# A change to a kernel

A Trainium2 kernel in raw Bass. Each change is traced through the code before it is run; then its result is given, and at the end why.

## The inputs

From the reference program:

~~~python
D_MODEL = 1024
BATCH = 1
SEQ = 128
DEPTH = 2
DEC_BATCH = 1
DEC_SEQ = 128
PAST_LEN = 128
GRID_W = 64
BLOCK = 128
WINDOW = 128
ROPE_BASE = 10000.0
A_HEADS = 8
A_KV_HEADS = 2
A_GROUP = A_HEADS // A_KV_HEADS
A_HEAD_DIM = 64
A_SCALE = A_HEAD_DIM ** -0.5
MLA_HEADS = 8
MLA_Q_RANK = 256
MLA_KV_RANK = 128
MLA_NOPE_DIM = 64
MLA_ROPE_DIM = 32
MLA_V_DIM = 64
MLA_SCALE = (MLA_NOPE_DIM + MLA_ROPE_DIM) ** -0.5
A_Q_W = A_HEADS * A_HEAD_DIM
A_KV_W = A_KV_HEADS * A_HEAD_DIM
AB_SPLITS = (A_Q_W, A_Q_W + A_KV_W, A_Q_W + 2 * A_KV_W,
             A_Q_W + 2 * A_KV_W + MLA_Q_RANK,
             A_Q_W + 2 * A_KV_W + MLA_Q_RANK + MLA_KV_RANK)
AB_IN_W = A_Q_W + 2 * A_KV_W + MLA_Q_RANK + MLA_KV_RANK + MLA_ROPE_DIM
AB_OUT_W = A_Q_W + MLA_HEADS * MLA_V_DIM
S5_WIDTH = D_MODEL
S5_GROUP_CH = 16
S5_GROUPS = S5_WIDTH // S5_GROUP_CH
S5_STATE = 64
N_EXPERTS = 64
TOP_K = 6
EXPERT_FF = 128
SHARED_FF = 128
ROUTED_SCALE = 2.5
N_EVEN = (DEPTH + 1) // 2
LN_EPS = 1e-5
~~~

The reference program's inputs, by name, type and shape:

~~~text
x_prompt: float32 [1, 128, 1024]
x_sample: float32 [1, 128, 1024]
c: float32 [1, 1024]
cache_attn_k: float32 [1, 1, 128, 2, 64]
cache_attn_v: float32 [1, 1, 128, 2, 64]
cache_mla_ckv: float32 [1, 1, 128, 128]
cache_mla_krope: float32 [1, 1, 128, 32]
state_ssm: float32 [1, 1, 2, 2, 64, 64]
c_ctx: float32 [1024]
ada_w: float32 [2, 1024, 6144]
ada_b: float32 [2, 6144]
ln_mix_g: float32 [2, 1024]
ln_mix_b: float32 [2, 1024]
ln_ffn_g: float32 [2, 1024]
ln_ffn_b: float32 [2, 1024]
w_in_ab: float32 [1, 1024, 1184]
attn_sink: float32 [1, 8]
mla_q_norm: float32 [1, 256]
mla_kv_norm: float32 [1, 128]
mla_w_uq: float32 [1, 256, 768]
mla_w_ukv: float32 [1, 128, 1024]
w_out_ab: float32 [1, 1024, 1024]
w_in_c: float32 [1, 1024, 1024]
s5_lam_re: float32 [1, 2, 64, 64]
s5_lam_im: float32 [1, 2, 64, 64]
s5_log_dt: float32 [1, 2, 64]
s5_b_re: float32 [1, 2, 64, 64, 16]
s5_b_im: float32 [1, 2, 64, 64, 16]
s5_c_re: float32 [1, 2, 64, 16, 64]
s5_c_im: float32 [1, 2, 64, 16, 64]
s5_d: float32 [1, 1024]
w_out_c: float32 [1, 1024, 2048]
router_w: float32 [2, 1024, 64]
router_bias: float32 [2, 64]
exp_w_gate: float32 [2, 64, 1024, 128]
exp_w_up: float32 [2, 64, 1024, 128]
exp_w_down: float32 [2, 64, 128, 1024]
sh_w_gate: float32 [2, 1024, 128]
sh_w_up: float32 [2, 1024, 128]
sh_w_down: float32 [2, 128, 1024]
~~~

## The kernel

This version passes the check below. Parts that the changes do not touch are left out, as marked.

~~~python
import math
from contextlib import ExitStack
import numpy as np
import concourse.bass as bass
from concourse import mybir
F32 = mybir.dt.float32
F32R = mybir.dt.float32r
U32 = mybir.dt.uint32
ALU = mybir.AluOpType
ACT = mybir.ActivationFunctionType
AX_X = mybir.AxisListType.X
P = 128
D = 1024
KD = D // P
TOK = 128
REQ = 2
# ... lines 17 to 33 left out
RING = 4
SLOT = 3 * KD * FF
SIDE = 8
# ... lines 37 to 42 left out
NAT = G5 // 4
# ... lines 44 to 107 left out
R_TRI = 0
# ... lines 109 to 114 left out
def gate_up_rows(inputs):
    halves = [np.asarray(inputs[k], dtype=np.float32).reshape(DEPTH, NE, P, D) for k in ("exp_w_gate", "exp_w_up")]
    return np.concatenate(halves, axis=3)
def build(nc, t, outs):
# ... lines 119 to 121 left out
    with top:
        def sb(name, shape, dt=F32, scope=top):
            return scope.enter_context(nc.sbuf_tensor(name, shape, dt))
        layer_sems = []
        def sem(name):
            layer_sems.append(nc.alloc_semaphore(name=name))
            return layer_sems[-1]
        def lasting_sem(name):
            return nc.alloc_semaphore(name=name)
        PS = top.enter_context(nc.psum_tensor("PS", [P, 8, 512], F32))
        table = sb("table", [P, T_W])
        ident = table[:, T_ID:T_ID + P]
        X = sb("X", [P, REQ, D])
        G = sb("G", [P, 2, REQ, D])
        COL = sb("COL", [P, 4, REQ, KD])
        eps = sb("eps", [P, 2])
        raw = [sb(f"raw{i}", [P, SLOT]) for i in range(RING)]
        gate_rows = nc.dram_tensor("gate_rows", [DEPTH, NE, REQ * TOK], F32, kind="Internal").ap()
        ada_rows = nc.dram_tensor("ada_rows", [10, REQ, D], F32, kind="Internal").ap()
# ... lines 141 to 155 left out
            links["act"] += 1
            ins.then_inc(act_link, 1)
            act.wait_ge(act_link, links["act"])
        def dve_step(dve, ins):
            links["dve"] += 1
            ins.then_inc(dve_link, 1)
            dve.wait_ge(dve_link, links["dve"])
        def store(eng, out, in_):
# ... lines 164 to 169 stand in the diff
        part_landed = [sem(f"part_slice_landed{j}") for j in range(SIDE)]
        part_bias_landed, part_used = sem("part_bias_landed"), sem("part_slices_used")
        part_ready, part_stored = sem("part_rows_ready"), sem("part_rows_stored")
        PARTS = [(0, 2), (0, 3), (0, 4), (0, 5), (1, 0), (1, 1), (1, 2), (1, 3), (1, 4), (1, 5)]
        def part_slice(sp, w, k, slot, landed):
            l, part = PARTS[w]
            view = t["ada_w"][l].rearrange("(p k) n -> p k n", k=KD)
            sp.dma_start(slot, view[:, k, part * D:(part + 1) * D]).then_inc(landed, 16)
        def part_bias(sp, w, bias, landed):
            l, part = PARTS[w]
            for r in range(REQ):
                sp.dma_start(bias[r:P:32, :], t["ada_b"][l, part * D:(part + 1) * D].rearrange("(q n) -> q n", q=4)).then_inc(landed, 16)
        def part_product(pe, bank, k, slot, col=0, first=0, last=KD - 1):
            for q in range(4):
                mm = pe.matmul(PS[32 * q:32 * q + 32, bank, col:col + 256], cs[:, k, :], slot[:, q * 256:q * 256 + 256],
                               start=(k == first), stop=(k == last), skip_group_check=True)
            return mm
        def part_rows(dve, w, rows, bank, bias, col=0):
            return dve.scalar_tensor_tensor(rows[:, :], PS[:, bank, col:col + 256], 1.0 if PARTS[w][1] in (1, 4) else 0.0, bias[:, :], ALU.add, ALU.add)
        def part_store(sp, w, rows, stored):
            for r in range(REQ):
                sp.dma_start(ada_rows[w, r].rearrange("(q n) -> q n", q=4), rows[r:P:32, :]).then_inc(stored, 16)
        def part_columns(sp, w, landed):
            s = {0: 0, 1: 1, 3: 2, 4: 3}[PARTS[w][1]]
            for r in range(REQ):
                sp.dma_start(COL[:, s, r, :], ada_rows[w, r].rearrange("(p k) -> p k", k=KD)).then_inc(landed, 16)
        def part_gate(sp, w, landed, tile=None):
            tile = G[:, PARTS[w][1] // 3, :, :] if tile is None else tile
            for r in range(REQ):
                sp.dma_start(tile[:, r, :], ada_rows[w, r:r + 1, :].partition_broadcast(P)).then_inc(landed, 16)
        class Modulate:
            def __init__(self, name, s, scope, columns_ready=None, channel=lambda k: slice(k, D, KD), hl=None):
# ... lines 202 to 217 left out
            def scalar(self, act):
                act.wait_ge(*self.columns_ready)
                for k in range(KD):
                    if k % 4 == 0:
                        act.wait_ge(self.turned, k // 4 + 1)
                    act.activation(self.HT[:, k, 0:TOK], PS[:, k // 4, k % 4 * P:k % 4 * P + P], ACT.Identity,
                                   bias=COL[:, self.s, 0, k:k + 1], scale=COL[:, self.s + 1, 0, k:k + 1]).then_inc(self.mod[0], 1)
                act.wait_ge(self.mod[0], KD)
                act.activation(self.h[:, :, 0:TOK], self.HT[:, :, 0:TOK], ACT.Copy).then_inc(self.hi[0], 1)
# ... lines 227 to 245 left out
        class Norm:
            def __init__(self, name, l, ffn, banks, out_ready, scope, g_ap, b_ap, tmp=None, gb=None, gate=None, small=None):
                self.name, self.l, self.ffn, self.banks, self.out_ready = name, l, ffn, banks, out_ready
                self.gb = sb(name + "_gain_bias", [P, 2, D], F32, scope) if gb is None else gb
                self.gate = G[:, ffn, :, :] if gate is None else gate
                self.tmp = sb(name + "_tmp", [P, REQ, D], F32, scope) if tmp is None else tmp
# ... lines 252 to 264 left out
            def vector(self, dve):
# ... lines 266 to 271 left out
                def summed(r):
                    dve_step(dve, dve.scalar_tensor_tensor(self.tmp[:, r, :], X[:, r, :], ALPHA, self.tmp[:, r, :], ALU.mult, ALU.add,
                                                           accum_out=self.st[:, r, 0:1]))
                    dve.tensor_scalar(self.st[:, r, 1:2], self.st[:, r, 0:1], 1.0 / D, None, ALU.mult).then_inc(self.mean, 1)
                    dve.tensor_scalar(self.st[:, r, 2:3], self.st[:, r, 0:1], -1.0 / D, None, ALU.mult).then_inc(self.mean, 1)
# ... lines 277 to 284 left out
                dve.wait_ge(gate_landed[self.l][self.ffn], 32)
# ... lines 286 to 295 left out
            def scalar(self, act):
                act.wait_ge(s_eps, 1)
                act_step(act, act.activation(self.rs[:, 0, 3:4], eps[:, 0:1], ACT.Sqrt))
                for r in range(REQ):
                    act.wait_ge(self.mean, 2 * r + 2)
                    act.activation(PS[:, self.banks[2 * r]:self.banks[2 * r] + 2, :].rearrange("p b n -> p (b n)"), self.tmp[:, r, :], ACT.Square,
                                   bias=self.st[:, r, 2:3], accum_out=self.mv[:, r, 0:1]).then_inc(self.var, 1)
                    act.wait_ge(self.var, r + 1)
                    act.activation(self.rs[:, r, 0:1], self.mv[:, r, 0:1], ACT.Sqrt, bias=eps[:, 0:1], scale=1.0 / D).then_inc(self.std, 1)
        class Project:
            def __init__(self, name, w, width, count, bank, lh, ll, scope, evac):
                self.name, self.width, self.count, self.bank, self.lh, self.ll, self.evac = name, width, count, bank, lh, ll, evac
                self.view = w.rearrange("(p k) n -> p k n", k=KD)
                self.wh = [sb(f"{name}_wh{i}", [P, KD, width], F32R, scope) for i in range(2)]
                self.wl = [sb(f"{name}_wl{i}", [P, KD, width], F32R, scope) for i in range(2)]
                self.landed = [sem(f"{name}_landed{i}") for i in range(RING)]
                self.hi, self.lo = sem(name + "_high"), sem(name + "_low")
                self.mm = sem(name + "_multiplied")
                self.ready = [sem(f"{name}_out{r}") for r in range(REQ)]
            def raw(self, b):
                return raw[b % RING][:, 0:KD * self.width].rearrange("p (k n) -> p k n", k=KD)
            def load(self, sp, b):
                sp.dma_start(self.raw(b), self.view[:, :, b * self.width:(b + 1) * self.width]).then_inc(self.landed[b % RING], 16)
# ... lines 319 to 323 left out
            def sync(self, sp):
                for b in range(RING, self.count):
                    sp.wait_ge(self.lo, b - RING + 1)
                    self.load(sp, b)
            def high(self, act, b):
                act.wait_ge(self.landed[b % RING], 16 * (b // RING + 1))
                wait(act, self.mm, 2 * (b - 1))
                if b == 0 and self.half_hi:
                    act.activation(self.wh[0][:, 0:KD // 2, :], self.raw(0)[:, 0:KD // 2, :], ACT.Copy).then_inc(self.half_hi, 1)
                    act.activation(self.wh[0][:, KD // 2:, :], self.raw(0)[:, KD // 2:, :], ACT.Copy).then_inc(self.hi, 1)
                    return
                act.activation(self.wh[b % 2][:, :, :], self.raw(b), ACT.Copy).then_inc(self.hi, 1)
# ... lines 336 to 347 left out
            def scalar(self, act, first=0):
                for b in range(first, self.count + 1):
                    if b < self.count:
                        self.high(act, b)
                        self.act_between(act, b)
                    if b and self.evac:
                        act.wait_ge(self.mm, 2 * b - 1)
                        self.evac(act, b - 1, 0).then_inc(self.ready[0], 1)
            def vector(self, dve, first=0):
                for b in range(first, self.count + 1):
                    if b < self.count:
                        self.low(dve, b)
                        self.dve_between(dve, b)
                    if b and self.evac:
                        dve.wait_ge(self.mm, 2 * b)
                        self.evac(dve, b - 1, 1).then_inc(self.ready[1], 1)
# ... lines 364 to 392 left out
        class Turn:
            def __init__(self, name, src, oh, ol):
                self.src, self.oh, self.ol = src, oh, ol
                self.turned, self.hi, self.lo = sem(name + "_turned"), sem(name + "_high"), sem(name + "_low")
# ... lines 397 to 403 left out
            def scalar(self, act):
                for q in range(4):
                    act.wait_ge(self.turned, q + 1)
                    act.activation(self.oh[:, q % 2 * 4:q % 2 * 4 + 4, q // 2 * TOK:q // 2 * TOK + TOK],
                                   PS[:, q, :].rearrange("p (k t) -> p k t", k=4), ACT.Copy).then_inc(self.hi, 1)
            def vector(self, dve):
                for q in range(4):
                    dve.wait_ge(self.hi, q + 1)
                    at = (slice(None), slice(q % 2 * 4, q % 2 * 4 + 4), slice(q // 2 * TOK, q // 2 * TOK + TOK))
                    dve.tensor_tensor(self.ol[at], PS[:, q, :].rearrange("p (k t) -> p k t", k=4), self.oh[at].bitcast(F32),
                                      ALU.subtract).then_inc(self.lo, 1)
        class Attend:
            def __init__(self, name, QT, KT, V, dim, scale, sink, merged, at, bufs):
                self.n, self.QT, self.KT, self.V, self.dim, self.scale, self.sink, self.merged, self.at = \
                    name, QT, KT, V, dim, scale, sink, merged, at
                self.Pb, self.PT = bufs
                self.st = sb(name + "_softmax", [P, 8, REQ, H], F32, mix_scope[0])
                self.scores, self.maxed = sem(name + "_scores"), sem(name + "_negmax")
                self.probs, self.tot, self.es = sem(name + "_probs"), sem(name + "_rowsums"), sem(name + "_sink_exp")
                self.pturn, self.pt = sem(name + "_probs_turned"), [sem(f"{name}_probsT{i}") for i in range(2)]
                self.pv, self.done = sem(name + "_values"), sem(name + "_merged")
# ... lines 425 to 493 left out
            def scalar(self, act):
# ... lines 495 to 504 left out
                for c in (0, 2, 4):
                    act.wait_ge(self.pturn, c + 1)
                    bank = [6, 7, 0, 1, 2, 3][c]
                    act.activation(self.PT[:, 4 * c * P:4 * (c + 1) * P], PS[:, bank, :], ACT.Copy).then_inc(self.pt[0], 1)
        mix_scope = [None]
        s5_spilled = lasting_sem("s5_tables_spilled")
        class S5Tables:
            MU, MU_1, MU2, MU_2, MU4, MU_4, MU3, MU_3, LAM, COEF, Q, LAM4, LAM8, LAM3, LAM5, W1 = range(16)
            DT, SINES, BASE, POWERS, MORE, PACKED, TABLES = 1, 5, 3, 4, 6, 7, 1
            def __init__(self, scope, mod, in0):
# ... lines 515 to 532 left out
            def load(self, sp):
                sp.dma_start(self.par[:, :, :], t["s5_par"]).then_inc(self.landed, 16)
                sp.dma_start(self.x0[:, :, :, :].rearrange("p a i q -> p (a i q)"), t["s5_x0"]).then_inc(self.landed, 16)
            def store(self, sp):
                sp.wait_ge(self.made, self.POWERS)
                sp.dma_start(rows_d.rearrange("p a x -> p (a x)"), self.powers).then_inc(s5_spilled, 16)
                sp.wait_ge(self.spill, self.TABLES)
                sp.dma_start(pf_d, self.pack[:, :, :]).then_inc(s5_spilled, 16)
                sp.dma_start(sc_d, self.sc[:, :]).then_inc(s5_spilled, 16)
                sp.wait_ge(s5_spilled, 48)
# ... lines 543 to 622 left out
            def more(self, dve):
# ... lines 624 to 639 left out
            def tables(self, act):
# ... lines 641 to 644 left out
                act.activation(pk[1][:, :, :, 1, :], pk[1][:, :, :, 0, :], ACT.Copy, scale=-1.0).then_inc(act_link, 1)
# ... lines 646 to 661 left out
                act.activation(pk[1][:, :, :, 0, :], pk[1][:, :, :, 1, :], ACT.Copy).then_inc(self.spill, 1)
# ... lines 663 to 691 left out
        def mixer0(project_in, project_out_holder):
            proj, merged = project_in.proj, project_in.merged
            ring, ring_landed = project_in.ring, project_in.ring_landed
            ckv, kcv, krc, norms, sink = project_in.ckv, project_in.kcv, project_in.krc, project_in.norms, project_in.sink
            landed = project_in.inputs_landed
            with ExitStack() as scope:
# ... lines 698 to 708 left out
                w_landed, w_used = [sem(f"mix0_slice_landed{j}") for j in range(RING)], sem("mix0_slices_used")
# ... lines 710 to 712 left out
                def mix0_slice(sp, k):
                    sp.dma_start(raw[k % RING][:, 0:2 * D], w_view[:, k, 0:2 * D]).then_inc(w_landed[k % RING], 16)
                with nc.Block() as block:
                    @block.sync
                    def _(sp):
# ... lines 718 to 727 left out
                        for k in range(RING, KD):
                            sp.wait_ge(w_used, k - RING + 1)
                            mix0_slice(sp, k)
                            if k == RING:
                                sp.wait_ge(b_zero, 2)
                                for r in range(REQ):
                                    sp.dma_start(bias0[r:P:32, :], t["ada_b"][0, 0:2 * D].rearrange("(q n) -> q n", q=4)).then_inc(b_landed, 16)
                        for j in range(RING):
                            sp.wait_ge(w_used, RING + j + 1)
# ... lines 737 to 753 left out
                    def _(pe):
                        pe.wait_ge(cond_ready, 1)
                        for k in range(KD):
                            pe.wait_ge(w_landed[k % RING], 16 * (k // RING + 1))
# ... lines 758 to 773 left out
                    def _(act):
                        act.wait_ge(c_landed, 32)
                        act.wait_ge(c_zero, 1)
                        act.activation(cs[:, :, 0:REQ], craw[:, :, :].rearrange("p r k -> p k r"), ACT.Silu).then_inc(cond_ready, 1)
                        s5.scalar(act)
                        mod.scalar(act)
                        pr.p.act_between = lambda act, b: s5.tables(act) if b == 3 else None
                        pr.p.scalar(act)
                        act.wait_ge(pr.p.ready[0], pr.p.count)
                    @block.vector
                    def _(dve):
                        dve.memset(cs[:, :, :], 0.0).then_inc(c_zero, 1)
                        dve.memset(bias0[:, :], 0.0).then_inc(b_zero, 1)
                        dve.memset(project_in.bias[:, :], 0.0).then_inc(b_zero, 1)
# ... lines 788 to 803 left out
                    def _(pool):
                        s5.gpsimd(pool)
            with ExitStack() as scope:
# ... lines 807 to 809 left out
                QT = sb("QT", [QK, REQ, H, TOK], F32, scope)
                KT = sb("KT", [QK, H, 3, TOK], F32, scope)
# ... lines 812 to 819 left out
                rows, bias, bias_landed = project_in.rows, project_in.bias, project_in.bias_landed
# ... lines 821 to 831 left out
                proj_v = proj
                atA = Attend("attA", QT, lambda h, s, n: KT[0:HD, h // GRP, s:s + n, :],
                             lambda h, s: (proj[:, s, A_V + h // GRP * HD:A_V + (h // GRP + 1) * HD] if s < 2
                                           else kcv[:, 1, h // GRP * HD:(h // GRP + 1) * HD]),
                             HD, SC_A, sink[:, :], merged, 0, (Pb, PT))
                atM = Attend("attM", QT, lambda h, s, n: KT[0:QK, h, s:s + n, :], lambda h, s: VM[:, s, h, :],
                             QK, SC_M, None, merged, H * HD, (Pb, PT))
                def part(pe, w, bank):
                    for k in range(KD):
                        pe.wait_ge(ring_landed[k], 16 * (w + 1))
                        part_product(pe, bank, k, ring[k]).then_inc(r_used, 1)
                def part_out(dve, w, bank):
                    dve.wait_ge(r_used, SIDE * (w + 1))
                    dve.wait_ge(bias_landed, 32 * (w + 1))
                    wait(dve, r_stored, 32 * w)
                    part_rows(dve, w, rows, bank, bias).then_inc(r_ready, 1)
                def part_next(sp, w):
                    for k in range(SIDE):
                        sp.wait_ge(r_used, SIDE * (w - 1) + k + 1)
                        part_slice(sp, w, k, ring[k], ring_landed[k])
                def part_away(sp, w):
                    sp.wait_ge(r_ready, w + 1)
                    part_store(sp, w, rows, r_stored)
                    if w < 2:
                        part_bias(sp, w + 1, bias, bias_landed)
                    sp.wait_ge(r_stored, 32 * (w + 1))
                    if w == 0:
                        part_gate(sp, w, gate_landed[0][0])
                    else:
                        part_columns(sp, w, ffn0_columns)
                for w, at in ((1, atA), (2, atM)):
                    at.pe_between = lambda pe, w=w: part(pe, w, 1)
                    at.pe_resume = lambda pe, w=w: pe.wait_ge(r_ready, w + 1)
                    at.dve_between = lambda dve, w=w: part_out(dve, w, 1)
# ... lines 866 to 879 left out
                def a_copy(eng, q):
# ... lines 881 to 887 left out
                    if q % 2 == 0:
                        eng.activation(dst, src, ACT.Copy).then_inc(a_t[0], 1)
                    else:
                        eng.tensor_copy(dst, src).then_inc(a_t[1], 1)
                def kv_copy(eng, i):
# ... lines 893 to 896 left out
                    if i % 2 == 0:
                        eng.activation(KM[:, i // 2, hs, 0:NOPE], v[:, :, 0:NOPE], ACT.Copy)
                        eng.activation(VM[:, i // 2, hs, :], v[:, :, NOPE:], ACT.Copy).then_inc(kv_e[0], 1)
# ... lines 900 to 903 left out
                def m_copy(eng, q):
# ... lines 905 to 907 left out
                    if q % 2 == 0:
                        eng.activation(dst, src, ACT.Copy).then_inc(m_t[0], 1)
                    else:
                        eng.tensor_copy(dst, src).then_inc(m_t[1], 1)
                with nc.Block() as block:
                    @block.sync
                    def _(sp):
                        store(sp, k_out[0, 0].rearrange("k h d -> k (h d)"), proj[:, 0, A_K:A_V])
                        store(sp, v_out[0, 0].rearrange("k h d -> k (h d)"), proj[:, 0, A_V:A_CQ])
                        store(sp, kr_out[0, 0], proj[:, 0, A_KR:W_AB])
                        part_next(sp, 1)
                        part_away(sp, 0)
                        sp.wait_ge(rmsed, 4)
                        store(sp, ckv_out[0, 0], ckv[:, 0, :])
                        part_next(sp, 2)
                        part_away(sp, 1)
                        for b in range(1, RING):
# ... lines 925 to 931 stand in the diff
                        for r in range(REQ):
                            act.activation(junk[:, 0:RQ], proj[:, r, A_CQ:A_CKV], ACT.Square, accum_out=rms[:, 0, 2 * r:2 * r + 1]).then_inc(sq, 1)
                            act.wait_ge(sq, 2 * r + 1)
                            act.activation(junk[:, 0:RKV], proj[:, r, A_CKV:A_KR], ACT.Square, accum_out=rms[:, 0, 2 * r + 1:2 * r + 2]).then_inc(sq, 1)
                            act.wait_ge(sq, 2 * r + 2)
                        act.wait_ge(msq, 2)
                        act.activation(rms[:, 2, :], rms[:, 1, :], ACT.Sqrt).then_inc(std, 1)
                        for q in (0, 2, 4):
# ... lines 940 to 942 left out
                        for q in range(2):
                            act.wait_ge(c_turn, q + 1)
                            if q == 0:
                                act.activation(cqT[:, :, :, :], PS[:, 6, :].rearrange("p (k r t) -> p k r t", k=2, r=2), ACT.Copy).then_inc(cT, 1)
                            else:
                                act.activation(ckvT[:, :, :], PS[:, 7, 0:3 * TOK].rearrange("p (s t) -> p s t", s=3), ACT.Copy).then_inc(cT, 1)
                        for i in range(4):
                            act.wait_ge(qm_mm, i + 1)
                            act.activation(QM[:, i // 2, i % 2 * 4:i % 2 * 4 + 4, :], PS[:, i, 0:4 * QK].rearrange("p (h d) -> p h d", h=4),
                                           ACT.Copy).then_inc(qm, 1)
# ... lines 953 to 958 left out
                    @block.vector
                    def _(dve):
                        rotate(dve, proj[:, 1, 0:A_V].rearrange("p (h d) -> p h d", d=HD), H + KV, HD // 4, table[:, T_RA:T_RM]).then_inc(roped, 1)
                        part_out(dve, 0, 7)
                        dve.wait_ge(roped, 1)
                        rotate(dve, proj[:, 1, A_KR:W_AB].unsqueeze(1), 1, ROPE // 4, table[:, T_RM:T_IO]).then_inc(kr_roped, 1)
# ... lines 965 to 970 left out
                        for r in range(REQ):
                            dve.scalar_tensor_tensor(cq[:, r, :], proj[:, r, A_CQ:A_CKV], rms[:, 0, 2 * r:2 * r + 1], norms[:, 0:RQ],
                                                     ALU.mult, ALU.mult).then_inc(rmsed, 1)
                            dve.scalar_tensor_tensor(ckv[:, r, :], proj[:, r, A_CKV:A_KR], rms[:, 0, 2 * r + 1:2 * r + 2], norms[:, RQ:],
                                                     ALU.mult, ALU.mult).then_inc(rmsed, 1)
                        dve.wait_ge(kr_roped, 1)
                        for s in range(3):
                            src = krc[:, :] if s == 2 else proj[:, s, A_KR:W_AB]
# ... lines 979 to 992 left out
                    @block.tensor
                    def _(pe):
# ... lines 995 to 997 left out
                        for q in range(4):
                            for i in range(4):
                                h = q % 2 * 4 + i
                                mm = pe.transpose(PS[0:HD, q, i * P:(i + 1) * P], proj[:, q // 2, h * HD:(h + 1) * HD], ident)
                            mm.then_inc(a_turn, 1)
                        for g in range(KV):
                            for s in range(3):
                                src = kcv[:, 0, g * HD:(g + 1) * HD] if s == 2 else proj[:, s, A_K + g * HD:A_K + (g + 1) * HD]
# ... lines 1006 to 1049 left out
        class In0:
            def __init__(self, scope):
                self.proj = sb("proj", [P, REQ, W_AB], F32, scope)
                self.merged = sb("merged", [P, REQ, D], F32, scope)
# ... lines 1054 to 1056 left out
                self.krc = sb("cache_kr", [P, ROPE], F32, scope)
                self.norms = sb("norm_gains", [P, RQ + RKV], F32, scope)
                self.sink = sb("sink_b", [P, H], F32, scope)
                self.inputs_landed = sem("attn_inputs_landed")
                side = sb("part_slices", [P, SIDE - 2, D], F32, scope)
                self.ring = [side[:, j, :] for j in range(SIDE - 2)] + [G[:, 1, r, :] for r in range(REQ)]
                self.ring_landed = part_landed
                self.bias = sb("part_bias", [P, 256], F32, scope)
                self.rows = sb("part_rows", [P, 256], F32, scope)
# ... lines 1066 to 1071 stand in the diff
            first_own = len(layer_sems)
            with ExitStack() as outer:
                in0 = In0(outer)
                wi = ab_width()
                def evac_in(eng, b, r):
                    src = PS[:, (2 * b + r) % 8, 0:wi]
                    dst = in0.proj[:, r, b * wi:(b + 1) * wi]
                    return eng.activation(dst, src, ACT.Copy) if r == 0 else eng.tensor_copy(dst, src)
                w_in_holder = LateProject("w_in_ab", t["w_in_ab"][0], wi, 4, lambda b, r: PS[:, (2 * b + r) % 8, 0:wi], None, None, evac_in)
                w_in_holder.view = t["w_in_ab"][0].rearrange("(k p) n -> p k n", p=P)
                in0.p = w_in_holder
                in0.alloc = w_in_holder.alloc
                w_out = LateProject("w_out_ab", t["w_out_ab"][0], 256, 4,
                                    lambda b, r: PS[:, 4 + 2 * r + b // 2, b % 2 * 256:b % 2 * 256 + 256], None, None, None)
                mixer0(in0, w_out)
                with ExitStack() as scope:
                    MTh = sb("mergedT_h", [P, KD, REQ * TOK], F32R, scope)
                    MTl = sb("mergedT_l", [P, KD, REQ * TOK], F32R, scope)
# ... lines 1090 to 1113 stand in the diff
                            w_out.vector(dve)
                            norm.vector(dve)
            nc.clear_and_free_semaphores(layer_sems[first_own:])
            del layer_sems[first_own:]
            nc.all_engine_barrier()
        class LateProject(Project):
            def __init__(self, name, w, width, count, bank, lh, ll, evac, landed=None):
                self.name, self.width, self.count, self.bank, self.lh, self.ll, self.evac = name, width, count, bank, lh, ll, evac
                self.view = w.rearrange("(p k) n -> p k n", k=KD)
                self.landed = landed or [sem(f"{name}_landed{i}") for i in range(RING)]
                self.hi, self.lo = sem(name + "_high"), sem(name + "_low")
                self.mm = sem(name + "_multiplied")
                self.ready = [sem(f"{name}_out{r}") for r in range(REQ)]
# ... lines 1127 to 1133 stand in the diff
                self.bias = sb("side_bias", [P, 256], F32, scope)
                self.rows = sb("side_rows", [P, 256], F32, scope)
# ... lines 1136 to 1141 stand in the diff
                    self.load(sp, m)
            def traffic(self, act, i):
                for m in (2 * i, 2 * i + 1):
                    if 0 <= m < N_SIDE * SIDE - RING:
                        act.wait_ge(part_used, SIDE * W_SIDE + m + 1)
                        self.load(act, m + RING)
# ... lines 1148 to 1185 stand in the diff
            PAIRED = FIRST_F - 2
            def __init__(self, scope, spare):
                mem = G[:, :, :, :].rearrange("p a r d -> p (a r d)")
                at = lambda a, n: mem[:, a:a + n]
                self.TM = at(0, 512)
                self.FT = [at(512 + 1024 * i, 1024) for i in range(2)]
                self.EX = [at(2560 + 512 * u, 512) for u in range(2)]
                self.EI = [at(3584 + 192 * b, 192) for b in range(2)]
# ... lines 1194 to 1211 left out
            def first(self, sp):
                for a in range(2):
                    self.load_e(sp, a)
# ... lines 1215 to 1241 left out
            def away(self, act, i, n):
# ... lines 1243 to 1249 left out
                act.activation(out[:, 2 * h:2 * h + 2, u, :], self.turn_at(h).rearrange("p (q x) -> p q x", q=2), ACT.Copy).then_inc(self.e_out, 1)
# ... lines 1251 to 1313 left out
            def vector(self, dve, i, half):
                if i < NAT:
                    self.into_state(dve, i, half)
                m = self.pair(i)
                if m is not None:
                    self.from_state(dve, 2 * m + half)
# ... lines 1320 to 1330 left out
        class Taps:
            def __init__(self):
                mem = G[:, :, :, :].rearrange("p a r d -> p (a r d)")
                self.centre, self.skip = mem[:, 2560:2816], mem[:, 2816:3072]
                self.landed, self.centre_made, self.stored = sem("s5_centre_landed"), sem("s5_centre_made"), sem("s5_taps_stored")
            def gpsimd(self, pool):
# ... lines 1337 to 1347 left out
                rows = taps[:, :, :, :].rearrange("p s a c -> p s (a c)")
                for q in range(4):
                    kt = kt_d[q].rearrange("t c x -> c t x")
                    pool.dma_start(kt[:, 0:CH, :], rows[32 * q:32 * q + C5, :, :]).then_inc(self.stored, 16)
                    pool.dma_start(kt[:, CH:2 * CH - 1, :], rows[32 * q + C5:32 * q + 2 * C5, 1:CH, :]).then_inc(self.stored, 16)
        class Channels:
            def __init__(self, name, s, HT, columns_ready):
                self.s, self.HT, self.columns_ready = s, HT, columns_ready
                self.turned = sem(name + "_turned")
                self.mod = [sem(f"{name}_modulated{r}") for r in range(REQ)]
# ... lines 1358 to 1364 left out
            def scalar(self, act):
                act.wait_ge(*self.columns_ready)
                for k in range(KD):
                    if k % 4 == 0:
                        act.wait_ge(self.turned, k // 4 + 1)
                    act.activation(self.HT[:, k, 0:TOK], PS[:, k // 4, k % 4 * P:k % 4 * P + P], ACT.Identity,
                                   bias=COL[:, self.s, 0, k:k + 1], scale=COL[:, self.s + 1, 0, k:k + 1]).then_inc(self.mod[0], 1)
            def vector(self, dve):
                dve.wait_ge(*self.columns_ready)
                for k in range(KD):
                    if k % 4 == 0:
                        dve.wait_ge(self.turned, k // 4 + 3)
                    dve.tensor_scalar(self.HT[:, k, TOK:], PS[:, 2 + k // 4, k % 4 * P:k % 4 * P + P],
                                      COL[:, self.s + 1, 1, k:k + 1], COL[:, self.s, 1, k:k + 1], ALU.mult, ALU.add).then_inc(self.mod[1], 1)
        class SparseMoe:
# ... lines 1380 to 1383 left out
            def __init__(self, l):
                self.l = l
                self.up_landed = [sem(f"moe{l}_up_landed{i}") for i in range(3)]
                self.down_landed = [sem(f"moe{l}_down_landed{i}") for i in range(3)]
                self.extra_up_landed = [sem(f"moe{l}_extra_up_landed{i}") for i in range(2)]
                self.extra_down_landed = [sem(f"moe{l}_extra_down_landed{i}") for i in range(2)]
            def expert(self, e):
                return t["exp_gate_up"][self.l, e], t["exp_w_down"][self.l, e]
            def load_up(self, sp, tile, source, landed):
                sp.dma_start(tile[:, 0:2 * D], source).then_inc(landed, 16)
            def load_down(self, sp, tile, source, landed):
                sp.dma_start(tile[:, 2 * D:3 * D], source).then_inc(landed, 16)
# ... lines 1396 to 1403 left out
            def run(self, prefetch, final):
# ... lines 1405 to 1407 left out
                with ExitStack() as scope:
                    ring = raw + [sb(f"{n}tile{q}", [P, SLOT], F32, scope) for q in range(8 if l else 4)]
# ... lines 1410 to 1412 left out
                    if l:
                        shared_at, side, s5 = 10, None, None
                        HT = columns(ring[11][:, 0:2 * D])
                        xg = [columns(G[:, i, :, :].rearrange("p r d -> p (r d)")) for i in range(2)]
                    else:
# ... lines 1418 to 1420 left out
                        HT = columns(spare[:, :])
# ... lines 1422 to 1459 left out
                    rest = (ring[4], ring[5], ring[6]) if l else (spare, xg[0][:, :, :].rearrange("p k t -> p (k t)"), ring[4])
                    gate_rows_of = rows_of(rest[2]) if l else xh[:, :, :, :].bitcast(F32).rearrange("p r k t -> p r (k t)")
                    norm = Norm(f"ln_ffn{l}", l, 1, [4, 5, 6, 7],
                                lambda e, r: e.wait_ge(*((s["combined"], steps) if r else (s["first_request_done"], 1))), scope,
                                t["ln_ffn_g"][l:l + 1, :], t["ln_ffn_b"][l:l + 1, :],
                                tmp=rows_of(rest[0]), gb=rows_of(rest[1]), gate=gate_rows_of, small=route[:, R_TRI:R_TRI + 36])
# ... lines 1466 to 1469 left out
                    with nc.Block() as block:
                        @block.sync
                        def _(sp):
                            sp.dma_start(rw, t["router_w"][l].rearrange("(p k) e -> p k e", k=KD)).then_inc(s["router_landed"], 16)
                            sp.dma_start(rb, t["router_bias"][l:l + 1, :].partition_broadcast(P)).then_inc(s["router_landed"], 16)
                            for a, k in enumerate(("sh_w_gate", "sh_w_up")):
                                sp.dma_start(shared[:, a * D:(a + 1) * D], t[k][l].rearrange("(p k) f -> p (k f)", k=KD)).then_inc(s["shared_up_landed"], 16)
# ... lines 1477 to 1505 left out
                            if side:
                                s5.finish(sp)
                                sp.wait_ge(part_stored, 32 * (W_SIDE + N_SIDE))
                            if final:
                                for r in range(REQ):
                                    sp.wait_ge(norm.done[r], 1)
# ... lines 1512 to 1514 left out
                        def _(pool):
# ... lines 1516 to 1523 left out
                            def rows(i, q, at, table, landed):
# ... lines 1525 to 1537 left out
                        def _(act):
# ... lines 1539 to 1588 left out
                        def _(dve):
# ... lines 1590 to 1684 left out
                        def _(pe):
# ... lines 1686 to 1757 left out
                            for i in range(steps):
# ... lines 1759 to 1814 left out
                                if building(i):
                                    pe.wait_ge(part_ready, W_SIDE + 1 + i)
# ... lines 1817 to 1840 left out
        def run_layer1():
            with ExitStack() as scope:
                w_in = LateProject("w_in_c", t["w_in_c"][0], 256, 4, lambda b, r: PS[:, (2 * b + r) % 8, 0:256], None, None, None, w_in_c_landed)
                w_out = LateProject("w_out_c", t["w_out_c"][0], 256, 8,
# ... lines 1845 to 1852 left out
                V = sb("s5_rows", [P, 2048], F32, scope)
                MF = sb("s5_inside", [P, 2 * 2048], F32, scope)
# ... lines 1855 to 1876 left out
                norm = Norm("ln_mix1", 1, 0, [0, 1, 4, 5], lambda e, r: e.wait_ge(glu, 2 * r + 2), scope, t["ln_mix_g"][1:2, :], t["ln_mix_b"][1:2, :],
                            tmp=MF[:, 2048:4096].rearrange("p (r d) -> p r d", r=REQ), gb=MF[:, 0:2048].rearrange("p (r d) -> p r d", r=2))
# ... lines 1879 to 1915 left out
                with nc.Block() as block:
                    @block.sync
                    def _(sp):
# ... lines 1919 to 1924 left out
                        def rows(b):
# ... lines 1926 to 1958 left out
                        for j in range(RING):
                            sp.wait_ge(w_out.lo, 5 + j)
                            moes[1].load_weights(sp, 0, j)
                    @block.tensor
                    def _(pe):
# ... lines 1964 to 2027 left out
                        w_out.pe_before = lambda pe, b: pe.wait_ge(g_lo, 1) if b == 0 else None
                        w_out.pe_half = lambda pe, b, r: pe.wait_ge(g_lo, 2) if b == 0 and r == 0 else None
                        w_out.tensor(pe)
                    @block.scalar
                    def _(act):
# ... lines 2033 to 2071 left out
                        act.wait_ge(w_out.mm, 16)
# ... lines 2073 to 2078 left out
                    def _(pool):
                        inside_taps.gpsimd(pool)
                    @block.vector
                    def _(dve):
# ... lines 2083 to 2103 left out
                        for j in range(NC5):
                            x = sc[:, 512:768] if j == 0 else X5[:, j % 2, :]
                            A = A5[:, 0, :]
# ... lines 2107 to 2113 left out
                            else:
                                first = A.rearrange("p (a i q r) -> p a i q r", a=NAT, i=2, q=4)[:, :, :, :, 0]
# ... lines 2116 to 2139 left out
        w_in_c_landed = [lasting_sem(f"w_in_c_landed{i}") for i in range(RING)]
        et_prefetched = [lasting_sem(f"s5_et_prefetched{i}") for i in range(RING)]
# ... lines 2142 to 2184 left out
~~~

## The check

Each version is built for the chip and then run in the instruction-level simulator with its race detector on. The run must end, and the outputs must be finite and agree with the reference within bounds. A version can fail by a data race, a semaphore race, a deadlock, NaN or inf, wrong values, a read of memory that it has not written, or a refusal by the build. The simulator fills memory that was never written with NaN and refuses most reads of bytes that still belong to an earlier tile. The race detector takes semaphore waits and drains, with what follows from them, as order. Queue order serves between TensorE's matmuls and transposes, except in the row-tile case below; on another engine it does not order a compute instruction's write after an earlier compute instruction's read, whatever the distance. It also counts as data races, when nothing orders them, two engines on one PSUM bank and 32-partition quadrant, reads included; two matmuls from different row tiles of one tiling mode into one bank and quadrant; and two Pool instructions in which different Q7 cores both read or both write the same 16 partitions, the cores being counted from each operand's start partition. A wait on an engine's compute instruction covers its earlier compute instructions. Most reads of SBUF or PSUM bytes last written under another tensor's name are refused, padding included.

## Change 1, to the kernel above

~~~diff
--- before.py
+++ after.py
@@ -164,6 +164,7 @@
             n_out[0] += 16
             eng.dma_start(out, in_).then_inc(s_out, 16)
         cs = sb("conditioning", [P, KD, 32])
+        late_rows = G[:, 1, 0, 0:512].rearrange("p (n x) -> p n x", n=2)
         cond_ready = lasting_sem("conditioning_ready")
         ffn0_columns, mix1_columns, ffn1_columns = [lasting_sem(n + "_columns_landed") for n in ("ffn0", "mix1", "ffn1")]
         gate_landed = [[lasting_sem(f"gate_{n}{l}_landed") for n in ("mix", "ffn")] for l in range(DEPTH)]
@@ -925,7 +926,9 @@
                             project_out_holder.load(sp, b)
                         sp.wait_ge(kv_mm, 6)
                         project_out_holder.load(sp, 0)
+                        part_next(sp, 3)
                         part_away(sp, 2)
+                        part_bias(sp, 3, bias, bias_landed)
                         sp.wait_ge(s_out, n_out[0])
                     @block.scalar
                     def _(act):
@@ -1066,6 +1069,61 @@
                 self.bias_landed = part_bias_landed
             def alloc(self, scope):
                 pass
+        class EarlyParts:
+            def __init__(self, in0, scope):
+                self.in0 = in0
+                more = sb("part_more_slices", [P, SIDE - REQ, D], F32, scope)
+                self.more = [more[:, j, :] for j in range(SIDE - REQ)] + [in0.proj[:, r, 0:D] for r in range(REQ)]
+                self.bias = sb("part_late_bias", [P, 2, 256], F32, scope)
+                self.zeroed, self.landed, self.bias_landed = sem("part_late_bias_zeroed"), sem("part_more_landed"), sem("part_late_bias_landed")
+                self.copied, self.raised = sem("part_rows_copied"), sem("part_bias_raised")
+            def load(self, sp):
+                for k in range(SIDE):
+                    part_slice(sp, 5, k, self.more[k], self.landed)
+                sp.wait_ge(self.zeroed, 2)
+                for n in range(2):
+                    part_bias(sp, 4 + n, self.bias[:, n, :], self.bias_landed)
+                for k in range(SIDE):
+                    sp.wait_ge(part_used, SIDE * 3 + k + 1)
+                    part_slice(sp, 4, k, self.in0.ring[k], part_landed[k])
+            def store(self, sp):
+                sp.wait_ge(part_ready, 4)
+                part_store(sp, 3, self.in0.rows, part_stored)
+                sp.wait_ge(part_stored, 32 * 4)
+                for n in range(2):
+                    sp.wait_ge(part_ready, 5 + n)
+                    part_store(sp, 4 + n, late_rows[:, n, :], part_stored)
+            def first(self, pe):
+                for k in range(KD):
+                    pe.wait_ge(part_landed[k], 16 * 4)
+                    part_product(pe, 7, k, self.in0.ring[k]).then_inc(part_used, 1)
+            def rest(self, pe):
+                for k in range(KD):
+                    pe.wait_ge(part_landed[k], 16 * 5)
+                    part_product(pe, 0, k, self.in0.ring[k]).then_inc(part_used, 1)
+                pe.wait_ge(self.landed, 16 * SIDE)
+                for k in range(KD):
+                    part_product(pe, 1, k, self.more[k]).then_inc(part_used, 1)
+            def vector(self, dve):
+                dve.wait_ge(part_used, SIDE * 4)
+                dve.wait_ge(part_bias_landed, 32 * 4)
+                dve.wait_ge(part_stored, 32 * 3)
+                part_rows(dve, 3, self.in0.rows, 7, self.in0.bias).then_inc(part_ready, 1)
+            def scalar(self, act):
+                for n in range(2):
+                    act.wait_ge(part_used, SIDE * (5 + n))
+                    act.activation(late_rows[:, n, :], PS[:, n, 0:256], ACT.Copy).then_inc(self.copied, 1)
+            def gpsimd(self, pool):
+                for n in range(2):
+                    pool.memset(self.bias[:, n, :], 0.0).then_inc(self.zeroed, 1)
+                pool.wait_ge(self.bias_landed, 64)
+                pool.tensor_scalar(self.bias[:, 1, :], self.bias[:, 1, :], 1.0, None, ALU.add).then_inc(self.raised, 1)
+                pool.wait_ge(part_ready, 4)
+                for n in range(2):
+                    pool.wait_ge(self.copied, n + 1)
+                    if n:
+                        pool.wait_ge(self.raised, 1)
+                    pool.tensor_tensor(late_rows[:, n, :], late_rows[:, n, :], self.bias[:, n, :], ALU.add).then_inc(part_ready, 1)
         def ab_width():
             return W_AB // 4
         def run_layer0():
@@ -1090,24 +1148,36 @@
                     w_out.lh, w_out.ll = MTh, MTl
                     w_out.alloc(scope)
                     turn = Turn("merged", in0.merged, MTh, MTl)
-                    norm = Norm("ln_mix0", 0, 0, [4, 5, 6, 7], lambda e, r: e.wait_ge(w_out.mm, 8), scope, t["ln_mix_g"][0:1, :], t["ln_mix_b"][0:1, :])
+                    parts = EarlyParts(in0, scope)
+                    w_out.dve_between = lambda dve, b: parts.vector(dve) if b == 0 else None
+                    w_out.pe_before = lambda pe, b: pe.wait_ge(part_ready, 4) if b == 2 else None
+                    norm = Norm("ln_mix0", 0, 0, [4, 5, 6, 7], lambda e, r: e.wait_ge(w_out.mm, 8), scope, t["ln_mix_g"][0:1, :], t["ln_mix_b"][0:1, :],
+                                tmp=in0.merged)
                     with nc.Block() as block:
                         @block.sync
                         def _(sp):
+                            parts.load(sp)
                             norm.sync(sp)
                             for j in range(RING):
                                 sp.wait_ge(w_out.lo, j + 1)
                                 moes[0].load_weights(sp, 0, j)
+                            parts.store(sp)
                         @block.tensor
                         def _(pe):
                             turn.tensor(pe)
+                            parts.first(pe)
                             pe.wait_ge(turn.lo, 4)
                             w_out.tensor(pe)
+                            parts.rest(pe)
                         @block.scalar
                         def _(act):
                             turn.scalar(act)
                             w_out.scalar(act)
                             norm.scalar(act)
+                            parts.scalar(act)
+                        @block.gpsimd
+                        def _(pool):
+                            parts.gpsimd(pool)
                         @block.vector
                         def _(dve):
                             turn.vector(dve)
@@ -1127,7 +1197,7 @@
             def alloc(self, scope):
                 self.wh = [sb(f"{self.name}_wh{i}", [P, KD, self.width], F32R, scope) for i in range(2)]
                 self.wl = [sb(f"{self.name}_wl{i}", [P, KD, self.width], F32R, scope) for i in range(2)]
-        N_SIDE, W_SIDE = 7, 3
+        N_SIDE, W_SIDE, RING_PARTS = 4, 6, 5
         class SideParts:
             def __init__(self, scope):
                 self.ring = sb("side_slices", [P, RING, D], F32, scope)
@@ -1136,6 +1206,9 @@
             def load(self, eng, m):
                 part_slice(eng, W_SIDE + m // SIDE, m % SIDE, self.ring[:, m % RING, :], part_landed[m % RING])
             def first(self, sp):
+                sp.wait_ge(part_stored, 32 * W_SIDE)
+                for w in (4, 5):
+                    part_columns(sp, w, mix1_columns)
                 sp.wait_ge(part_ready, W_SIDE + 1)
                 part_bias(sp, W_SIDE, self.bias, part_bias_landed)
                 for m in range(RING):
@@ -1148,38 +1221,39 @@
                 if i % 4 == 2 and i // 4 + 1 < N_SIDE:
                     act.wait_ge(part_ready, W_SIDE + i)
                     part_bias(act, W_SIDE + i // 4 + 1, self.bias, part_bias_landed)
-                if i % 4 == 0 and i:
+                if i % 4 == 0 and 0 < i <= 4 * N_SIDE:
                     act.wait_ge(part_ready, W_SIDE + 1 + i)
                     part_store(act, W_SIDE + i // 4 - 1, self.rows, part_stored)
-                if i % 4 == 1 and i > 4:
+                if i % 4 == 1 and 4 < i <= 4 * N_SIDE + 1:
                     w = W_SIDE + i // 4 - 1
                     part = PARTS[w][1]
                     if part not in (2, 5):
                         act.wait_ge(part_stored, 32 * (w + 1))
                         part_columns(act, w, mix1_columns if part < 2 else ffn1_columns)
             def gate(self, act, tile):
-                act.wait_ge(part_stored, 32 * (W_SIDE + 1))
-                part_gate(act, W_SIDE, gate_landed[0][1], tile)
+                part_gate(act, 3, gate_landed[0][1], tile)
             def cleared(self, dve):
                 dve.memset(self.bias[:, :], 0.0).then_inc(part_ready, 1)
             def vector(self, dve, i):
-                if i == 0:
+                if i == 0 or i > 4 * N_SIDE:
                     return
                 n, chunk = divmod(i - 1, 4)
                 w = W_SIDE + n
                 dve.wait_ge(part_used, SIDE * W_SIDE + 2 * i)
                 if chunk == 0:
-                    dve.wait_ge(part_bias_landed, 32 * (w + 1))
+                    dve.wait_ge(part_bias_landed, 32 * (4 + n + 1))
                     dve.wait_ge(part_stored, 32 * w)
                     part_rows(dve, w, self.rows, 2, self.bias, 256).then_inc(part_ready, 1)
                 else:
                     dve.wait_ge(part_ready, W_SIDE + i)
                     dve.tensor_tensor(self.rows[:, :], PS[:, 2, 256:512], self.rows[:, :], ALU.add).then_inc(part_ready, 1)
             def tensor(self, pe, i):
+                if i >= 4 * N_SIDE:
+                    return
                 pe.wait_ge(part_ready, W_SIDE + 1 + i)
                 for m in (2 * i, 2 * i + 1):
                     n, y = divmod(m, SIDE)
-                    pe.wait_ge(part_landed[y % RING], 16 * SIDE // RING * n + 16 * (W_SIDE + y // RING + 1))
+                    pe.wait_ge(part_landed[y % RING], 16 * SIDE // RING * n + 16 * (RING_PARTS + y // RING + 1))
                     part_product(pe, 2, y, self.ring[:, y % RING, :], 256, 2 * i % SIDE, 2 * i % SIDE + 1).then_inc(part_used, 1)
         class S5Build:
             FIRST_F = 11
~~~

### Trace

1. Hunks in order.
 - `late_rows` is a view of `G[:, 1, 0, 0:512]`, two rows of 256.
 - The mixer0 sync stream gains `part_next(sp, 3)` and `part_bias(sp, 3, ...)`.
 - `EarlyParts` builds parts 3, 4 and 5 in PSUM banks 7, 0 and 1. It adds a 24 KiB slice tile, a 2 KiB bias tile and five semaphores, and reuses `proj[:, r, 0:D]` as two slices.
 - `run_layer0` wires it in with `dve_between`, `pe_before` and a gpsimd stream, and `ln_mix0` gets `tmp=in0.merged`.
 - `N_SIDE, W_SIDE, RING_PARTS = 4, 6, 5`.
 - `first` loads columns 4 and 5. The act side, `vector` and `tensor` get bounds on i, and `gate` loses its wait.

2. Do part 3's slices overwrite live data? `part_next(sp, 3)` waits `r_used` for 17, 18, ..., 24 before slice k, so each part 2 slice has been consumed. The landing counts become 64. `part_away(sp, 2)` already needed `r_ready` 3, hence all 24 products, so the added waits bring no new cycle. The bias load follows that `r_ready` 3 wait, after the DVE read of part 2's bias; its count becomes 128.

3. `parts.load` writes eight slices of part 5, two of them into `proj`. Their readers ran in the previous block: its output stores end under `s_out`, and attention's reads precede the block end. All eight use one semaphore, and the only wait is the full 128. The bias memsets give `zeroed` 2 before the bias DMAs; those four DMAs give `bias_landed` 64, the value Pool waits for. Part 4's slice k then waits `part_used` 25..32, which `parts.first` supplies right after the transposes from slices already requested. There is no cycle.

4. Is bank 7 shared? `parts.first` writes it, and `w_out` uses banks `4 + 2 * r + b // 2`, so b = 2 and 3 with r = 1 also use bank 7. `pe_before` at b = 2 waits `part_ready` 4. DVE issues that row after `low(dve, 0)`, with `part_used` 32, bias 128 and `part_stored` 96 all reachable. PE does not need b = 2 for any of them. The products span four column tiles over the full 128 rows, so row tiles do not arise. The bank is ordered.

5. Banks 0 and 1 in `rest`: the turn's readers finished at `turn.lo` 4, which PE waited for before `w_out`. ScalarE reads bank 0 at `part_used` 40 while PE writes bank 1, then bank 1 at 48. The norm writes banks 4 to 7, apart from these.

6. `late_rows` overlaps `ring[6]`, which is `G[:, 1, 0, :]`. The first copy waits for 40, which is after every part 4 product has read its slice. Part 5 uses `more`, not `ring`. Pool adds after `copied` 1 and 2. The increment of part 5's bias (part index 1, so 1.0 is right) has a `raised` wait before use. The Trainium skill's GPSIMD page warns that consecutive Pool instructions are no barrier between cores; every operand here starts at partition 0, and the dependent read has its wait. All operands are SBUF, legal for Pool.

7. `part_ready` has two writers: DVE makes 4, and Pool waits for 4 before making 5 and 6. SP waits for 4, 5 and 6 in turn. The stores reach `part_stored` 192, and 128 is awaited before the next two stores. No increment can stand in for another.

8. `tmp=in0.merged`: the norm's output wait is `w_out.mm` 8. PE completes in order, so the transposes of `merged` are finished. The shapes agree.

9. Space: the scope grows by 26 KiB and loses the 8 KiB `tmp`. The known tiles come to about 75016 + 45984 + 83968 = 204968 bytes, against roughly 212992. The width of `table` and the small tiles are left out, so the total cannot be formed.

10. Side counts in the MoE. `part_used` starts at 48 = 8 * 6. `part_landed[0..3]` start at 80, and the first side slice waits 16 * 6 = 96. The bias wait is 32 * 5 = 160 against 128 + 32. The end is 32 * 10 = 320. `gate` reads `ada_rows[3]`; SP waited `part_stored` 128 in the previous block and the barrier follows. These agree.

11. Columns 4 and 5 go to COL 0 and 1, last read in mixer0, after a `part_stored` 192 wait. `late_rows` lies under `FT[1]` (1536..2560 of G). SP's 192 wait precedes the side slices that PE and DVE need, though the writers of `FT` are left out.

12. How far does `part_ready` rise now? `cleared` makes 7. `vector` returns for i = 0 and for i > 16, so i = 1..16 add one each, and the last value is 23. Before the change it rose once per called step, as far as 4 + 28 = 32.

13. Who else waits on it? The MoE's PE stream has `if building(i):` and `pe.wait_ge(part_ready, W_SIDE + 1 + i)`, untouched. At i = 1 it asks for 8, at i = 16 for 23, at i = 17 for 24. Nothing makes 24: `vector(17)` returns, and no other printed line increments `part_ready` afterwards.

14. Is `building(17)` true? Its definition is left out. The printed lines bear on it. `vector` runs `into_state` for i < NAT, and `pair(i)` with `FIRST_F = 11` starts the second half late, so the S5 build plausibly runs past step 16. The new returns at `i > 4 * N_SIDE` and `i >= 4 * N_SIDE` would serve little if callers stopped by `N_SIDE`. `SideParts.tensor` carries the same wait itself, so the outer one apparently guards other PE work, such as the S5 build's. If `building` instead is bounded by 4 * N_SIDE, the wait tops out at 23 at most and holds.

15. Weighing: the new layer-0 block closes throughout; its riskiest access is bank 7, closed by the `part_ready` 4 wait at b == 2. The remaining fault is the untouched PE wait that asks for 24 from a semaphore ending at 23. If it is reached, PE stops at step 17 on every schedule and the other engines follow. The forecast is a hang in the layer-0 MoE, with real doubt because `building` is unseen.

Verdict before the run: it deadlocks (chance of passing: 38 in 100).

### Result

The version passed the check. It also gave the right result on a Trainium2 chip.

## Why change 1 passed

A near version failed with a semaphore race:

~~~text
SemaphoreRace: DVE (I-1854) waits for semaphore $122 part_bias_landed >= 128, which can be met by SP (I-766) (incremented it to 112), SP (I-767) (incremented it to 128) and also by SP (I-1422) (incremented it to 176), SP (I-1423) (incremented it to 192): on hardware the wait may pass after either.
~~~

From that version to this one:

~~~diff
--- before.py
+++ after.py
@@ -1076,5 +1076,5 @@
                 self.more = [more[:, j, :] for j in range(SIDE - REQ)] + [in0.proj[:, r, 0:D] for r in range(REQ)]
                 self.bias = sb("part_late_bias", [P, 2, 256], F32, scope)
-                self.zeroed, self.landed = sem("part_late_bias_zeroed"), sem("part_more_landed")
+                self.zeroed, self.landed, self.bias_landed = sem("part_late_bias_zeroed"), sem("part_more_landed"), sem("part_late_bias_landed")
                 self.copied, self.raised = sem("part_rows_copied"), sem("part_bias_raised")
             def load(self, sp):
@@ -1083,5 +1083,5 @@
                 sp.wait_ge(self.zeroed, 2)
                 for n in range(2):
-                    part_bias(sp, 4 + n, self.bias[:, n, :], part_bias_landed)
+                    part_bias(sp, 4 + n, self.bias[:, n, :], self.bias_landed)
                 for k in range(SIDE):
                     sp.wait_ge(part_used, SIDE * 3 + k + 1)
@@ -1117,5 +1117,5 @@
                 for n in range(2):
                     pool.memset(self.bias[:, n, :], 0.0).then_inc(self.zeroed, 1)
-                pool.wait_ge(part_bias_landed, 32 * 6)
+                pool.wait_ge(self.bias_landed, 64)
                 pool.tensor_scalar(self.bias[:, 1, :], self.bias[:, 1, :], 1.0, None, ALU.add).then_inc(self.raised, 1)
                 pool.wait_ge(part_ready, 4)
@@ -1242,5 +1242,5 @@
                 dve.wait_ge(part_used, SIDE * W_SIDE + 2 * i)
                 if chunk == 0:
-                    dve.wait_ge(part_bias_landed, 32 * (w + 1))
+                    dve.wait_ge(part_bias_landed, 32 * (4 + n + 1))
                     dve.wait_ge(part_stored, 32 * w)
                     part_rows(dve, w, self.rows, 2, self.bias, 256).then_inc(part_ready, 1)
~~~

The weak place is the count by which DVE learns that part 3's bias has landed: `dve.wait_ge(part_bias_landed, 32 * 4)`. The mixer block issues that bias last, after `part_away(sp, 2)`, and waits only for `s_out`, so its two DMAs may still be in flight when `parts.load` issues the biases of parts 4 and 5.

In the near version those four DMAs also counted on `part_bias_landed`. It stood at 96, and they add 64. Thus 160 is reachable without part 3's 32, and 128 could be met without its bias. The message names this: I-766 and I-767 reach 112 and 128, but I-1422 and I-1423 can meet the wait too.

The DMA page states the rule: DMAs finish independently, and two in flight on one semaphore can fill each other's count.

Here `part_late_bias_landed` takes the late biases, and Pool waits for all 64 of it. Only part 3's pair can lift `part_bias_landed` from 96 to 128. The next increment comes in `SideParts.first` after `part_ready` 7, hence after DVE's wait, and `32 * (4 + n + 1)` asks for 160, matching 128 + 32.

The trace in hindsight. Steps 14 and 15 went wrong. Step 13's arithmetic holds: `part_ready` ends at 23, and `wait_ge(part_ready, W_SIDE + 1 + i)` would ask for 24 at i = 17. But step 14 took `building(17)` as plausible from the new returns. Those returns suggest only that `vector` is called past step 16 and `tensor` past step 15, not that the guarded wait is reached there. The pass shows that no wait for 24 is reached. The printed `if i < NAT`, with `NAT = G5 // 4` and `S5_GROUPS` equal to 64, likely bounds the building steps at 16, so the largest wait would be 23; step 14 named such a bound and ranked it second.

Step 3 counted 64 on `bias_landed` without asking why it is separate or whether part 3's bias was still in flight. Step 10's 160 is right but never linked to it. Step 7's "No increment can stand in for another" covered only row and store counts.

To carry over. When a change issues further DMAs while an earlier one may be in flight, recount each wait on a shared semaphore with the earlier DMA missing; if the value can then be reached, order the later ones after the wait or after the increments that it counts, or wait for the full count of them all, or give them their own semaphore, and with their own semaphore later constants must drop by their count.
